# A change to a kernel

A Trainium2 kernel in Tile. Each change is traced through the code before it is run; then its result is given, and at the end why.

## The inputs

From the reference program:

~~~python
D_MODEL = 1024
BATCH = 1
SEQ = 256
DEPTH = 4
GRID_W = 64
CTX_LEN = 256
N_MIXERS = 3
N_HG = (DEPTH + 2) // 3
N_RW = (DEPTH + 1) // 3
N_MLA = DEPTH // 3
NORM_EPS = 1e-6
D_FF = 2816
FFN_CONV_W = 3
HG_HEADS = 8
HG_DK = D_MODEL // HG_HEADS
HG_DV = D_MODEL // HG_HEADS
HG_CHUNK = 64
RW_HEAD = 64
RW_HEADS = D_MODEL // RW_HEAD
RW_DECAY_LORA = 64
RW_AAA_LORA = 64
RW_GATE_LORA = 160
RW_LN_EPS = 64e-5
MLA_HEADS = 16
MLA_NOPE = 64
MLA_ROPE = 32
MLA_V = 64
MLA_Q_LORA = 256
MLA_KV_LORA = 256
MLA_SCALE = (MLA_NOPE + MLA_ROPE) ** -0.5
ROPE_BASE = 10000.0
Q_BLOCK = 128
kernel_name = 'hybrid_hgrn2_rwkv7_mla_prefix_trunk'
_first_inputs = setup_inputs
_narrow_inputs = setup_inputs
~~~

The reference program's inputs, by name, type and shape:

~~~text
x: float32 [1, 256, 1024]
c: float32 [1, 1024]
ctx: float32 [1, 256, 1024]
c_ctx: float32 [1024]
w_mod: float32 [4, 1024, 6144]
b_mod: float32 [4, 6144]
norm1: float32 [4, 1024]
norm2: float32 [4, 1024]
ffn_w_in: float32 [4, 1024, 5632]
ffn_conv: float32 [4, 3, 2816]
ffn_conv_b: float32 [4, 2816]
ffn_w_out: float32 [4, 2816, 1024]
hg_w_in: float32 [2, 1024, 5120]
hg_lb: float32 [2, 2, 1024]
hg_norm: float32 [2, 128]
hg_w_o: float32 [2, 1024, 1024]
rw_mu: float32 [1, 6, 1024]
rw_w_rkv: float32 [1, 3, 1024, 1024]
rw_w0: float32 [1, 2, 1024]
rw_w1: float32 [1, 2, 1024, 64]
rw_w2: float32 [1, 2, 64, 1024]
rw_a0: float32 [1, 2, 1024]
rw_a1: float32 [1, 2, 1024, 64]
rw_a2: float32 [1, 2, 64, 1024]
rw_g1: float32 [1, 1024, 160]
rw_g2: float32 [1, 160, 1024]
rw_k_k: float32 [1, 1024]
rw_k_a: float32 [1, 1024]
rw_r_k: float32 [1, 16, 64]
rw_ln_w: float32 [1, 1024]
rw_ln_b: float32 [1, 1024]
rw_w_o: float32 [1, 1024, 1024]
mla_w_dqkv: float32 [1, 1024, 544]
mla_q_norm: float32 [1, 256]
mla_kv_norm: float32 [1, 256]
mla_w_uq: float32 [1, 256, 1536]
mla_w_ukv: float32 [1, 256, 2048]
mla_w_o: float32 [1, 1024, 1024]
norm_f: float32 [1024]
~~~

## The kernel

This version passes the check below. Parts that the changes do not touch are left out, as marked.

~~~python
import math
from contextlib import ExitStack, nullcontext
import numpy as np
import concourse.bass as bass
import concourse.tile as tile
from concourse import mybir
from concourse.masks import make_identity
F32 = mybir.dt.float32
F32R = mybir.dt.float32r
AF = mybir.ActivationFunctionType
ALU = mybir.AluOpType
PSUM = bass.MemoryType.PSUM
P = 128
D = 1024
KT = D // P
NT = 512
CTX = 256
DEPTH = 4
DFF = 2816
FB = DFF // P
EPS = 1e-6
HG_MM = 3
HG_TR = 1
# ... lines 24 to 36 stand in the diff
RP_L = (1, 3, 5, 7)
RP_T2 = 5
RW_T2 = 6
RW_TAG = {"t": "ax", "s": "ax", "g": "ax", "m": "ax", "r": "ax"}
RW_N = {"ax": 4, "w": 2, "y": 1}
RW_STAGE = 112.9
RW_B = 1
RW_W = 1
RW_BO = 2
RW_VT = 1
# ... lines 47 to 52 stand in the diff
          ("DVE", "PE"): 0.2, ("DVE", "DVE"): 0.127, ("DVE", "Act"): 0.13, ("DVE", "Pool"): 0.1, ("DVE", "SP"): 1.3,
          ("Act", "PE"): 0.26, ("Act", "DVE"): 0.2, ("Act", "Act"): 0.143, ("Act", "Pool"): 0.2, ("Act", "SP"): 1.3,
          ("Pool", "PE"): 0.26, ("Pool", "DVE"): 0.2, ("Pool", "Act"): 0.2, ("Pool", "Pool"): 0, ("Pool", "SP"): 1.3,
          ("SP", "PE"): 0, ("SP", "DVE"): 0, ("SP", "Act"): 0, ("SP", "Pool"): 0, ("SP", "SP"): 0}
RW_COST = {"end": 0.01, "vload": (0.73, 1.2), "vhigh": 0.52, "vlow": 0.6, "vmm": (2.62, 0.0, 6144), "vkeep": 0.48, "vout": (0.73, 1.2),
# ... lines 58 to 60 left out
           "gather": (2.3, 1.0), "ones": 0.04, "iout": (5.3, 1.5), "pair": (1.07, 0.0, 256), "keepw": 0.4, "corner": 0.63, "bturn": 0.34,
# ... lines 62 to 106 left out
SEGS = [(0, 256), (256, 512)]
# ... lines 108 to 116 left out
    def tile(self, ring):
        return {"ring": ring, "left": 0, "end": 0.0}
    def add(self, engine, name, fn, deps=(), takes=(), uses=(), tag=None, cost=None):
# ... lines 120 to 130 left out
        free, live, ready, order = {}, {r: [] for r in self.rings}, [], []
# ... lines 132 to 198 left out
class Trunk:
    def __init__(self, tc, stack, a):
# ... lines 201 to 204 left out
        self.cst = stack.enter_context(tc.tile_pool(name="cst", bufs=1, reuse_waits="tile"))
        self.dr = stack.enter_context(tc.tile_pool(name="dr", bufs=2, space=bass.MemoryType.DRAM, reuse_waits="tile"))
# ... lines 207 to 213 stand in the diff
        self.pax = st.enter_context(self.tc.tile_pool(name="pax", bufs=ax, space=PSUM, reuse_waits="tile"))
    def psmm(self):
        return self.pmm.tile([P, NT], F32, tag="mm", name="mm")
    def psax(self, tag="ax", bufs=None):
        return self.pax.tile([P, NT], F32, tag=tag, name=tag, bufs=bufs)
    def consts(self):
        nc = self.nc
        self.ident = self.cst.tile([P, P], F32, name="ident")
        make_identity(nc, self.ident)
        self.ones = self.cst.tile([P, 2], F32, name="ones")
# ... lines 224 to 233 left out
        self.xT = [self.cst.tile([P, NT], F32, name=f"xT{k}") for k in range(KT)]
# ... lines 235 to 301 left out
        steps = self.mod(l, raw, psum1)
        for _ in range(5):
# ... lines 304 to 308 left out
        self.sc = self.cst.tile([P, KT, 32], F32, name="sc")
# ... lines 310 to 312 left out
    def mod_tiles(self, l):
        m = self.md.tile([P, 48, 2], F32, tag="mod", name="mod")
        g1 = self.md.tile([P, 16, 2], F32, tag="g1", name="g1")
        self.mods[l] = (m, g1)
    def mod_part(self, l, g, pt):
        nc = self.nc
        m, g1 = self.mods[l]
# ... lines 320 to 331 left out
    def mod(self, l, raw, psum=None):
        nc = self.nc
        psum = psum or self.psax
        self.mod_tiles(l)
        for g in range(3):
            ps = psum()
            for k in range(KT):
                if k % 2 == 0:
                    yield
                for i in range(4):
                    t = raw()
                    c0 = (4 * g + i) * NT
# ... lines 344 to 352 left out
    def mod_in_pool(self, l, st, bufs):
        mp = st.enter_context(self.tc.tile_pool(name="mp", bufs=bufs, reuse_waits="tile"))
        return self.mod(l, lambda: mp.tile([P, NT], F32, tag="mraw", name="mraw"))
    def split(self, pool, src, tag, eng_lo=None, n=NT):
        nc = self.nc
        hi = pool.tile([P, NT], F32R, tag=tag, name=tag + "h")
        lo = pool.tile([P, NT], F32R, tag=tag, name=tag + "l")
        nc.scalar.copy(hi, src)
        (eng_lo or nc.vector).tensor_tensor(out=lo, in0=src, in1=hi.bitcast(F32), op=ALU.subtract)
# ... lines 362 to 368 stand in the diff
            f = t.rearrange("p a b -> p (a b)")[:, :nk * nc_]
            return f.rearrange("p (a b) -> p a b", b=nc_)
        r, h, w = v(raw), v(hi), v(lo)
        nc.sync.dma_start(out=r, in_=ap)
        nc.scalar.copy(h, r)
        nc.vector.tensor_tensor(out=w, in0=r, in1=h.bitcast(F32), op=ALU.subtract)
        return h, w
    def presplit(self, st):
        nc, a = self.nc, self.a
        pool = st.enter_context(self.tc.tile_pool(name="pre", bufs=2, reuse_waits="tile"))
        self.pre = {}
        for n, w in (("k", a["rw_w_rkv"][0, 1]), ("r", a["rw_w_rkv"][0, 0]), ("v", a["rw_w_rkv"][0, 2]), ("o", a["rw_w_o"][0])):
            self.pre[n] = self.dr.tile([P, 2, KT, D], F32, tag=f"pre{n}", name=f"pre{n}", bufs=1)
            for k in range(KT):
                for c in (slice(0, NT), slice(NT, D)):
                    raw = pool.tile([P, NT], F32, tag="praw", name="praw", bufs=1)
# ... lines 385 to 392 left out
    def mm3(self, ps, wh, wl, xh, xl, start, stop):
        nc = self.nc
        nc.tensor.matmul(ps, lhsT=wh, rhs=xh, start=start, stop=False)
        nc.tensor.matmul(ps, lhsT=wh, rhs=xl, start=False, stop=False)
        nc.tensor.matmul(ps, lhsT=wl, rhs=xh, start=False, stop=stop)
    def dense2(self, wap, c0, k0, xs, sl):
        v = wap.rearrange("(k p) n -> p k n", p=P)
        nk = len(xs)
        ps = [self.psmm(), self.psmm()]
        for ks in range(0, nk, 4):
            ke = min(ks + 4, nk)
            wh, wl = self.weights(v[:, k0 + ks:k0 + ke, c0:c0 + 256], ke - ks, 256)
            for k in range(ks, ke):
                for b in range(2):
                    self.mm3(ps[b][:, sl], wh[:, k - ks, b * P:(b + 1) * P], wl[:, k - ks, b * P:(b + 1) * P],
                             xs[k][0][:, sl], xs[k][1][:, sl], k == 0, k == nk - 1)
        return ps
    def dense1(self, wap, c0, k0, xs, sl):
        v = wap.rearrange("(k p) n -> p k n", p=P)
        nk = len(xs)
        ps = self.psmm()
        wh, wl = self.weights(v[:, k0:k0 + nk, c0:c0 + P], nk, P)
# ... lines 415 to 417 left out
    def rsqrt(self, src, shape, scale, eps):
        nc = self.nc
        v, r, t = (self.sm.tile(shape, F32, tag=f"rs{i}{shape[1]}", name=f"rs{i}") for i in range(3))
        nc.vector.tensor_scalar(out=v, in0=src, scalar1=scale, scalar2=eps, op0=ALU.mult, op1=ALU.add)
        nc.scalar.activation(r, v, AF.Ln)
        nc.scalar.activation(r, r, AF.Exp, scale=-0.5)
        nc.vector.tensor_tensor(out=t, in0=r, in1=r, op=ALU.mult)
        nc.vector.scalar_tensor_tensor(out=t, in0=t, scalar=-0.5, in1=v, op0=ALU.mult, op1=ALU.mult)
        nc.vector.scalar_tensor_tensor(out=r, in0=t, scalar=1.5, in1=r, op0=ALU.add, op1=ALU.mult)
        return r
    def table(self, name="natural_log_exp_and_others"):
        self.tc.keep_in_program_order(self.nc.scalar.preload_act_table_set(name))
    def rstd(self, src, n, scale, eps, segtiles, ps=("ax", None), t2=("t2", None)):
        nc = self.nc
        st = self.psax(*ps)
        lo, hi = segtiles[0] * P, (segtiles[-1] + 1) * P
        sqs = []
        for k, t in enumerate(src):
            sq = self.t2(*t2)
            nc.scalar.activation(sq[:, lo:hi], t[:, lo:hi], AF.Square)
            if len(src) == 8 and k not in (0, 4, 7):
                acc = sqs[-1]
                (nc.gpsimd if k < 4 else nc.vector).tensor_tensor(out=acc[:, lo:hi], in0=acc[:, lo:hi], in1=sq[:, lo:hi], op=ALU.add)
            else:
                sqs.append(sq)
        for k, sq in enumerate(sqs):
            for j in segtiles:
                nc.tensor.matmul(st[:, j:j + 1], lhsT=sq[:, j * P:(j + 1) * P], rhs=self.ones[:, 0:1],
                                 start=(k == 0 and j == segtiles[0]),
                                 stop=(k == len(sqs) - 1 and j == segtiles[-1]))
        j0, j1 = segtiles[0], segtiles[-1] + 1
        rr = self.rsqrt(st[:, j0:j1], [P, j1 - j0], scale, eps)
        bc = self.psax(*ps)
        for j in segtiles:
            nc.tensor.transpose(bc[:, j * P:(j + 1) * P], rr[:, j - j0:j - j0 + 1].to_broadcast([P, P]), self.ident)
        return bc
    def norm_mod(self, l, w, segs, pool, tag, tiles=None, ps=("ax", None)):
        nc = self.nc
        self.table()
        m, g1 = self.mods[l]
        toks = [j for s in segs for j in (2 * s, 2 * s + 1)]
        bc = self.rstd(self.xT, D, 1.0 / D, EPS, toks, ps)
        out = []
        for k in range(KT):
            xn = self.t2()
            if tiles is not None:
                nc.vector.tensor_tensor(out=xn, in0=self.xT[k], in1=bc, op=ALU.mult)
                for s in segs:
                    sl = slice(*SEGS[s])
                    nc.scalar.activation(tiles[k][:, sl], xn[:, sl], AF.Identity, scale=g1[:, 8 * w + k, s:s + 1], bias=m[:, 24 * w + k, s:s + 1])
                out.append(tiles[k])
                continue
            hi = pool.tile([P, NT], F32R, tag=tag, name=tag + "h")
            lo = pool.tile([P, NT], F32R, tag=tag, name=tag + "l")
            for s in segs:
                sl = slice(*SEGS[s])
                sh = m[:, 24 * w + k, s:s + 1]
                nc.vector.scalar_tensor_tensor(out=xn[:, sl], in0=self.xT[k][:, sl], scalar=g1[:, 8 * w + k, s:s + 1],
                                               in1=bc[:, sl], op0=ALU.mult, op1=ALU.mult)
                nc.scalar.activation(hi[:, sl], xn[:, sl], AF.Identity, bias=sh)
                nc.vector.scalar_tensor_tensor(out=lo[:, sl], in0=xn[:, sl], scalar=sh, in1=hi[:, sl].bitcast(F32),
# ... lines 479 to 484 stand in the diff
        nc = self.nc
        m, _ = self.mods[l]
        for s in segs:
            sl = slice(*SEGS[s])
            nc.vector.scalar_tensor_tensor(out=self.xT[n][:, sl], in0=ps[:, sl], scalar=m[:, which * 8 + n, s:s + 1],
                                           in1=self.xT[n][:, sl], op0=ALU.mult, op1=ALU.add)
# ... lines 491 to 512 left out
    def sigm(self, src, sl, t2=("t2", None)):
# ... lines 514 to 518 left out
    def silu(self, src, sl, t2=("t2", None)):
        nc = self.nc
        l = self.sigm(src, sl, t2)
        nc.scalar.activation(l[:, sl], l[:, sl], AF.Exp, scale=-1.0)
        nc.vector.tensor_tensor(out=l[:, sl], in0=l[:, sl], in1=src[:, sl], op=ALU.mult)
        return l
    def hgrn(self, l, j, segs, start=None):
        nc, a = self.nc, self.a
        sl = slice(SEGS[segs[0]][0], SEGS[segs[-1]][1])
        allt = slice(0, NT)
# ... lines 529 to 535 stand in the diff
            self.tp = st.enter_context(self.tc.tile_pool(name="ht", bufs=HG_T2, reuse_waits="tile"))
            sp = st.enter_context(self.tc.tile_pool(name="hs", bufs=16, reuse_waits="tile"))
            it = [hp.tile([P, D], F32, name=f"it{q}") for q in range(4)]
            nxt = iter(()) if start is None else self.start(
# ... lines 540 to 548 stand in the diff
                    for k in range(2):
                        for q in range(4):
                            ts = slice(q * P, (q + 1) * P)
                            hh, hl = h[k0 + k]
                            first, last = k0 + k == 0, k0 + k == KT - 1
                            nc.tensor.matmul(ps[q], lhsT=hh[:, ts], rhs=wh[:, k], start=first, stop=False)
                            nc.tensor.matmul(ps[q], lhsT=hh[:, ts], rhs=wl[:, k], start=False, stop=False)
                            nc.tensor.matmul(ps[q], lhsT=hl[:, ts], rhs=wh[:, k], start=False, stop=last)
                for q in range(4):
                    nc.scalar.copy(it[q][:, n0:n0 + NT], ps[q])
# ... lines 559 to 569 left out
            def gates(hd):
                q = self.silu(self.dense1(W, hd * P, 0, h, sl), sl)
                kf, lf = [], []
                for d in range(2):
# ... lines 574 to 578 left out
                    if j > 0:
# ... lines 580 to 582 left out
                        nc.scalar.activation(L, L, AF.Ln, scale=om, bias=lb)
# ... lines 584 to 586 left out
            os_ = []
            pre = gates(0)
            for hd in range(8):
                cur = pre
                if hd < 7:
                    pre = gates(hd + 1)
# ... lines 593 to 605 stand in the diff
        nc.scalar.activation(t[:, sl], o[:, sl], AF.Identity, scale=self.col("hg_norm", j))
        nc.vector.tensor_tensor(out=t[:, sl], in0=t[:, sl], in1=g[:, sl], op=ALU.mult)
        bc = self.rstd([o], P, 1.0 / P, EPS, list(range(sl.start // P, 4)), ("rd", HG_RD), ("rd", 4))
        nc.vector.tensor_tensor(out=t[:, sl], in0=t[:, sl], in1=bc[:, sl], op=ALU.mult)
        hi = pool.tile([P, NT], F32R, tag="oh", name="oh", bufs=16)
        lo = pool.tile([P, NT], F32R, tag="oh", name="ol", bufs=16)
        nc.scalar.copy(hi[:, sl], t[:, sl])
        nc.vector.tensor_tensor(out=lo[:, sl], in0=t[:, sl], in1=hi[:, sl].bitcast(F32), op=ALU.subtract)
        return hi, lo
    def hg_prep(self, j, q, kk, lf, sp, c_lo):
# ... lines 616 to 618 left out
        for d in range(2):
# ... lines 620 to 622 left out
            src = lf[d]
# ... lines 624 to 654 left out
    def hg_scan(self, hd, pre, it, att_m, am_bd, sp, c_lo):
        nc = self.nc
        qe, pe, kT, kq = pre
        nb = 4 - c_lo // 2
# ... lines 659 to 691 left out
        S = [{}, {}]
        orders = [list(range(8)), [3, 2, 1, 0, 7, 6, 5, 4]]
        for d in range(2):
            cur = None
            od = orders[d]
            for i, c in enumerate(od[:-1]):
# ... lines 698 to 702 left out
                new = sp.tile([P, P], F32, tag="S", name="S")
# ... lines 704 to 708 left out
                S[d][od[i + 1]] = new
        o = self.psax("at", HG_AT)
        ops = []
        for blk in range(c_lo // 2, 4):
            ops.append((2 * blk, it[blk][:, hs], am[:, blk, :]))
        for d in range(2):
            for c in range(c_lo, 8):
                if c in S[d]:
                    ops.append((c, S[d][c], qe[d][:, c * 64:c * 64 + 64]))
# ... lines 718 to 723 stand in the diff
        with ExitStack() as st:
            rk = st.enter_context(tc.tile_pool(name="rk", bufs=1, side="right", reuse_waits="tile"))
            r, k, v, x = (self.dr.tile([KT, P, NT], F32, tag=f"rw{n}", name=f"rw{n}", bufs=1) for n in "rkvx")
            xg = [[rk.tile([P, NT], F32R, name=f"xg{d}{i}") for i in range(2)] for d in range(2)]
            so = [rk.tile([P if i < 2 else 96, NT], F32R, name=f"so{i}") for i in range(3)]
            wg = self.dr.tile([P, 8, D], F32, tag="wg", name="wg", bufs=1)
            wo = self.dr.tile([P, 3, D], F32, tag="wo", name="wo", bufs=1)
# ... lines 731 to 748 left out
            with tc.tile_pool(name="zp", bufs=1, reuse_waits="tile") as zp:
# ... lines 750 to 755 left out
            sv = st.enter_context(ExitStack())
            pv = sv.enter_context(tc.tile_pool(name="pv", bufs=16, reuse_waits="tile"))
            with ExitStack() as s1:
                xv = self.rw_project(l, s1, pv, r, k, xg, so, wg, wo, rn, sel, hone)
            with ExitStack() as s2:
                self.rw_scan(l, s2, sv, zd, rows_of, xv, r, k, v, x, xg, so, wg, wo, rn, sel, half, kc, hone)
    def rw_project(self, l, st, pv, r, k, xg, so, wg, wo, rn, sel, hone):
        nc, a, tc = self.nc, self.a, self.tc
        self.open_w(st)
# ... lines 765 to 771 stand in the diff
            h3, d3 = (t.rearrange("p (s t) -> p s t", t=256) for t in (h[i], d))
            if i in RP_D:
# ... lines 774 to 777 left out
                continue
# ... lines 779 to 783 left out
        sl = slice(0, NT)
        def mix(j):
            xs = []
# ... lines 787 to 792 left out
        def two(n, k0, n0):
            _, hi, lo = (t.rearrange("p (a b) -> p a b", b=NT) if t is not None else t for t in self.wtiles(False))
# ... lines 795 to 797 left out
        def dense4(name, xs, done, nxt):
            for n0 in range(0, D, NT):
# ... lines 800 to 802 left out
                for k0 in range(0, KT, 2):
                    wh, wl = two(name, k0, n0)
# ... lines 805 to 812 left out
        def lora(ap, m, xs):
            raw, hi, lo = self.wtiles()
# ... lines 815 to 852 left out
        xs = mix(1)
        ps = lora(both(a["rw_w1"][0]), P, xs)
# ... lines 855 to 867 left out
        xs = dense4("k", mix(2), done_k, 4)
# ... lines 869 to 877 left out
        ps = self.psax()
# ... lines 879 to 882 left out
        ps = lora(both(a["rw_a1"][0]), P, xs)
# ... lines 884 to 886 left out
        xs = mix(5)
# ... lines 888 to 903 left out
        g1 = a["rw_g1"][0].rearrange("(k p) n -> p k n", p=P)
        ps = lora([(0, P, g1[:, :, :P])], P, xs)
        t = self.t2("kp", 6)
        nc.scalar.activation(t, ps, AF.Tanh, scale=0.5)
# ... lines 908 to 910 left out
        ps = lora([(32 * i, 32, g1[:, :, P:]) for i in range(3)], 96, xs)
# ... lines 912 to 917 left out
    def rw_scan(self, l, st, sv, zd, rows_of, xv, dr_, dk, dv, dx, xg, so, wg, wo, rn, sel, half, kc, hone):
# ... lines 919 to 923 left out
        tp = st.enter_context(tc.tile_pool(name="st", bufs=RW_T2, side="right", reuse_waits="tile"))
        bp = st.enter_context(tc.tile_pool(name="sb", bufs=4, side="right", reuse_waits="tile"))
        sp = st.enter_context(tc.tile_pool(name="ss", bufs=4, side="right", reuse_waits="tile"))
        c1 = st.enter_context(tc.tile_pool(name="sc", bufs=1, side="right", reuse_waits="tile"))
        vp = sv.enter_context(tc.tile_pool(name="vp", bufs=2, reuse_waits="tile"))
        late = {}
        def lp():
            if not late:
                sv.close()
                late["p"] = st.enter_context(tc.tile_pool(name="sl", bufs=2, reuse_waits="tile"))
# ... lines 934 to 958 left out
            x = tp.tile([P, NT], F32, tag="t2", name="t2")[:, :P]
# ... lines 960 to 969 left out
        def t2():
            return tp.tile([P, NT], F32, tag="t2", name="t2")
# ... lines 972 to 982 left out
        J = [{} for _ in range(8)]
# ... lines 984 to 990 left out
        def scaled(n, res):
# ... lines 992 to 1010 left out
                    nc.tensor.matmul(g["bc"][:, halves[s]], lhsT=sel[:, 2 * (p0 + s):2 * (p0 + s) + 2].rearrange("p a b -> p (a b)"), rhs=rn[:, ts], start=True, stop=True)
# ... lines 1012 to 1041 left out
            def x(d, i):
                if not i:
                    res[d]["X"] = bp.tile([P, 8, 2, 64], F32, tag="X", name="X")
                X = res[d]["X"]
# ... lines 1046 to 1063 left out
                t = g["ks"] = res[0]["bo"] = lp().tile([P, NT], F32, tag="bo", name="bo", bufs=RW_BO)
# ... lines 1065 to 1086 left out
            t, kk = tile_of(S), tile_of("t2")
# ... lines 1088 to 1092 left out
                    t, e[d, i] = tile_of(S), tile_of("t2")
# ... lines 1094 to 1105 left out
                kas[d] = tile_of("t2")
# ... lines 1107 to 1119 left out
            kh = tile_of("t2")
            j["khigh"] = job("Act", "high", khigh, [j["rk"]], [kh], [ks])
            kl = tile_of("t2")
# ... lines 1123 to 1125 left out
        def products(n, res):
            g, j = {}, J[n]
            def product(d, c0):
# ... lines 1129 to 1132 left out
                X, B = res[d]["X"], Bs[d][n % RW_B]
# ... lines 1134 to 1192 left out
                    res[d]["S"] = lp().tile([P, 8, 2, 64], F32, tag="S", name="S", bufs=2)
# ... lines 1194 to 1197 left out
                    nc.gpsimd.tensor_copy(res[d]["S"][HR[h], 0:8:4, h], late["fin"][HR[h], d, p0:p0 + 2])
# ... lines 1199 to 1210 left out
            def step(t):
                x, m = res[0]["inv"], 15 - t
                w = sp.tile([P, 64], F32, tag="itmp", name="itmp", bufs=2)[:, :t * m].rearrange("p (s c) -> p s c", c=m)
                nc.vector.tensor_tensor(out=w, in0=x[:, :t, t:t + 1].to_broadcast([P, t, m]), in1=x[:, t:t + 1, t + 1:].to_broadcast([P, t, m]), op=ALU.mult)
                nc.vector.tensor_tensor(out=x[:, :t, t + 1:], in0=x[:, :t, t + 1:], in1=w, op=ALU.add)
# ... lines 1216 to 1327 left out
                sc = g["sc", d] = lp().tile([P, 2, 64], F32, tag=f"sc{d}", name="sc", bufs=1)
# ... lines 1329 to 1374 left out
                            nc.vector.scalar_tensor_tensor(out=o, in0=src, scalar=pc[q, i:i + 1], in1=g["sc", d][q, s], op0=ALU.mult, op1=ALU.add)
# ... lines 1376 to 1436 left out
                nc.gpsimd.tensor_tensor(out=g["sl"], in0=g["sq"], in1=g["sh"].bitcast(F32), op=ALU.subtract)
# ... lines 1438 to 1467 left out
                g["hi"] = lp().tile([P, NT], F32R, tag="oh", name="oh", bufs=1)
                nc.scalar.copy(g["hi"], g["t"])
            def low():
                g["lo"] = lp().tile([P, NT], F32R, tag="ol", name="ol", bufs=1)
                nc.gpsimd.tensor_tensor(out=g["lo"], in0=g["t"], in1=g["hi"].bitcast(F32), op=ALU.subtract)
# ... lines 1473 to 1484 left out
                    late["acc"] = lp().tile([P, 4, NT], F32, tag="acc", name="acc", bufs=1)
# ... lines 1486 to 1542 left out
                t = tile_of("t2")
# ... lines 1544 to 1578 left out
        def modulation(layers):
# ... lines 1580 to 1583 left out
                t = g["raw", u] = sp.tile([P, 4, 256], F32, tag="mraw", name="mraw", bufs=1)
# ... lines 1585 to 1591 left out
                    nc.tensor.matmul(g["ps"][32 * c:32 * c + 32, halves[f]], lhsT=self.sc[:, k, :], rhs=g["raw", u][:, c], start=k == 0 and f == 0,
                                     stop=k == KT - 1 and f == 1, tile_position=(0, 32 * c))
            def keep():
# ... lines 1595 to 1606 left out
                t = tile_of("mraw")
# ... lines 1608 to 1631 left out
    def perm_split(self, hi, lo, raw, base, dst, nk):
        nc = self.nc
        def v(t, c, b):
            return t[:, :, c:c + 32].rearrange("p k (a b i) -> p k a b i", a=2, b=2)[:, :, :, b, :]
        for b in range(2):
# ... lines 1637 to 1643 stand in the diff
        sl = slice(0, NT)
# ... lines 1645 to 1651 stand in the diff
            sp = st.enter_context(self.tc.tile_pool(name="ms", bufs=8, reuse_waits="tile"))
            rope = hp.tile([P, NT], F32, name="rope")
# ... lines 1654 to 1663 stand in the diff
                    t = self.t2()
                    nc.scalar.activation(t, ps[b], AF.Identity, scale=self.col(nm, b))
                    nc.vector.tensor_tensor(out=t, in0=t, in1=bc, op=ALU.mult)
                    xs.append(self.split(ap2(hp, 8), t, "lat"))
                lat.append(xs)
            cq, ckv = lat
            raw, hi, lo = self.wtiles()
            r3 = raw[:, :KT * 96].rearrange("p (k c) -> p k c", c=96)
# ... lines 1672 to 1689 left out
            def group(h0):
                raw, qh, ql = self.wtiles()
# ... lines 1692 to 1697 left out
                wh, wl = self.weights(ukv[:, :, h0 * P:h0 * P + 512], 2, 512)
                for q in range(4):
                    ps = self.psax("pt", ML_PT)
                    ts = slice(q * P, (q + 1) * P)
                    for k in range(2):
# ... lines 1703 to 1705 left out
                        nc.tensor.matmul(o3, lhsT=xh[:, ts], rhs=v[0], start=k == 0, stop=False)
                        nc.tensor.matmul(o3, lhsT=xh[:, ts], rhs=v[1], start=False, stop=False)
                        nc.tensor.matmul(o3, lhsT=xl[:, ts], rhs=v[0], start=False, stop=k == 1)
                    (nc.vector.tensor_copy if q % 2 else nc.scalar.copy)(vt[q][:, h0 * 64:h0 * 64 + 256], ps[:, :256])
                return h4, l4, wh, wl
            def probs(hd, w):
                h4, l4, wh, wl = w
                i = hd % 4
# ... lines 1714 to 1720 stand in the diff
                    self.mm3(ps, wh[:, k, i * P:(i + 1) * P], wl[:, k, i * P:(i + 1) * P], ckv[k][0], ckv[k][1], k == 0, k == 1)
                key = kt[hd % 4]
                nc.scalar.copy(key[:64], ps[:64])
                pb = []
                for q in range(4):
                    n = CTX if q < 2 else NT
                    sc = self.psax("sc", ML_SC)
                    nc.tensor.matmul(sc[:, :n], lhsT=q_s[:, q * P:(q + 1) * P], rhs=key[:, :n], start=True, stop=True)
# ... lines 1729 to 1735 stand in the diff
                    nc.vector.tensor_scalar(out=p[:, :n], in0=p[:, :n], scalar1=sm, scalar2=None, op0=ALU.mult)
                    pb.append(p)
                return pb
            def turned(pb):
                pt = []
                for kk in range(3):
                    ps = self.psax("pt", ML_PT)
# ... lines 1743 to 1749 left out
            def attended(hd, pts):
# ... lines 1751 to 1759 left out
                return self.split(ap2(hp, 16), t, "h")
            os_, pbs, pts = [], [], []
            for hd in range(16 + ML_LAG):
# ... lines 1763 to 1766 left out
                d = hd - ML_LAG
                if d >= 0:
# ... lines 1769 to 1776 stand in the diff
        n = ns * 256
        conv = self.off["ffn_conv"] + l * 3 * FB
        cb = self.off["ffn_conv_b"] + l * FB
        def seg3(t):
            return t[:, sl].rearrange("p (s t) -> p s t", t=256)
# ... lines 1782 to 1792 stand in the diff
            for j0, j1 in ((0, 12), (12, 22)):
                us = []
# ... lines 1795 to 1801 stand in the diff
                        c = self.t2()
                        nc.scalar.activation(c[:, sl], pa[b][:, sl], AF.Identity, bias=self.prm[:, cb + j + b:cb + j + b + 1], scale=w[1])
                        c3, p3 = seg3(c), seg3(pa[b])
# ... lines 1805 to 1807 left out
                        nc.scalar.activation(s[:, sl], c[:, sl], AF.Silu)
                        ss.append(s)
# ... lines 1810 to 1823 stand in the diff
    def final(self):
        nc = self.nc
        out = self.a["out"]
# ... lines 1827 to 1834 stand in the diff
                nc.vector.scalar_tensor_tensor(out=xn[:, CTX:], in0=self.xT[k][:, CTX:], scalar=self.col("norm_f", k), in1=bc[:, CTX:],
                                               op0=ALU.mult, op1=ALU.mult)
                for j in range(2):
                    ps = self.psax()
                    nc.tensor.transpose(ps[:, :P], xn[:, CTX + j * P:CTX + (j + 1) * P], self.ident)
# ... lines 1840 to 1842 left out
class ap2:
    def __init__(self, pool, bufs):
        self.pool, self.bufs = pool, bufs
    def tile(self, shape, dt, tag, name):
        return self.pool.tile(shape, dt, tag=tag, name=name, bufs=self.bufs)
# ... lines 1848 to 1862 left out
    return {"rope": t, "sel": sel}
def trunk(tc, **a):
# ... lines 1865 to 1879 stand in the diff
_INS = ["x", "c", "ctx", "c_ctx", "w_mod", "b_mod", "norm1", "norm2", "ffn_w_in", "ffn_conv", "ffn_conv_b", "ffn_w_out", "hg_w_in",
        "hg_lb", "hg_norm", "hg_w_o", "rw_mu", "rw_w_rkv", "rw_w0", "rw_w1", "rw_w2", "rw_a0", "rw_a1", "rw_a2", "rw_g1", "rw_g2",
        "rw_k_k", "rw_k_a", "rw_r_k", "rw_ln_w", "rw_ln_b", "rw_w_o", "mla_w_dqkv", "mla_q_norm", "mla_kv_norm", "mla_w_uq",
        "mla_w_ukv", "mla_w_o", "norm_f"]
# ... lines 1884 to 1891 left out
    for name, table in extra().items():
# ... lines 1893 to 1900 left out
~~~

## The check

Each version is built for the chip and then run in the instruction-level simulator with its race detector on. The run must end, and the outputs must be finite and agree with the reference within bounds. A version can fail by a data race, a semaphore race, a deadlock, NaN or inf, wrong values, a read of memory that it has not written, or a refusal by the build. The simulator fills memory that was never written with NaN and refuses most reads of bytes that still belong to an earlier tile. Tile gives a tile its slot at its first write; tiles of one tag take their slots in the order in which the code first writes them, while other ready work may be reordered; a deadlock over slots is found when the kernel is built.

## Change 1, to the kernel above

~~~diff
--- before.py
+++ after.py
@@ -24,13 +24,12 @@
 HG_AT = 1
 HG_S = 2
 HG_RD = 1
-HG_T2 = 14
+HG_T2 = 12
 HG_A = 6
 ML_MM = 4
 ML_SC = 2
 ML_PT = 1
 ML_O = 1
-ML_P = 10
 ML_LAG = 1
 RP_X = 32
 RP_D = (2, 4, 6)
@@ -47,6 +46,7 @@
 RW_RO = 3
 RW_G2 = 1
 RW_OW = 2
+FF_U = 32
 RW_VW = 2
 RW_M = 40
 RW_LAT = {("PE", "PE"): 0, ("PE", "DVE"): 0.2, ("PE", "Act"): 0.2, ("PE", "Pool"): 0.2, ("PE", "SP"): 1.3,
@@ -207,7 +207,8 @@
         self.md = stack.enter_context(tc.tile_pool(name="md", bufs=4, reuse_waits="tile"))
         self.sm = stack.enter_context(tc.tile_pool(name="sm", bufs=2, reuse_waits="tile"))
         self.mods = {}
-    def open_w(self, st):
+    def open_w(self, st, raw=4):
+        self.wraw = raw
         self.wp = st.enter_context(self.tc.tile_pool(name="wp", bufs=3, reuse_waits="tile"))
     def open_ps(self, st, mm=4, ax=4):
         self.pmm = st.enter_context(self.tc.tile_pool(name="pmm", bufs=mm, space=PSUM, reuse_waits="tile"))
@@ -362,7 +363,7 @@
         return hi, lo
     def weights(self, ap, nk, nc_):
         nc = self.nc
-        raw = self.wp.tile([P, 4, 256], F32, tag="wraw", name="wraw", bufs=4)
+        raw = self.wp.tile([P, 4, 256], F32, tag="wraw", name="wraw", bufs=self.wraw)
         hi = self.wp.tile([P, 4, 256], F32R, tag="whi", name="whi")
         lo = self.wp.tile([P, 4, 256], F32R, tag="wlo", name="wlo")
         def v(t):
@@ -479,6 +480,109 @@
                                                op0=ALU.add, op1=ALU.subtract)
             out.append((hi, lo))
         return out
+    def open_n(self, st):
+        self.nq = st.enter_context(self.tc.tile_pool(name="nq", bufs=1, reuse_waits="tile"))
+        self.tail = None
+    def settle(self, l, which, n, src, segs, last):
+        nc = self.nc
+        m, _ = self.mods[l]
+        sl = slice(SEGS[segs[0]][0], SEGS[segs[-1]][1])
+        x = self.xT[n]
+        for s in segs:
+            q = slice(*SEGS[s])
+            nc.vector.scalar_tensor_tensor(out=x[:, q], in0=src(s), scalar=m[:, which * 8 + n, s:s + 1], in1=x[:, q], op0=ALU.mult, op1=ALU.add)
+        if n == 0 and "acc" not in self.sq:
+            self.sq["acc"] = self.nq.tile([P, NT], F32, tag="acc", name="acc", bufs=1)
+        if n == 0:
+            nc.scalar.activation(self.sq["acc"][:, sl], x[:, sl], AF.Square)
+            return
+        if last:
+            if n not in self.sq:
+                self.sq[n] = self.nq.tile([P, NT], F32, tag="sq", name="sq", bufs=2)
+            nc.scalar.activation(self.sq[n][:, sl], x[:, sl], AF.Square)
+            return
+        t = self.nq.tile([P, NT], F32, tag="sq", name="sq", bufs=2)
+        nc.scalar.activation(t[:, sl], x[:, sl], AF.Square)
+        a = self.sq["acc"]
+        nc.vector.tensor_tensor(out=a[:, sl], in0=a[:, sl], in1=t[:, sl], op=ALU.add)
+    def norm_stat(self, segs, psum):
+        nc = self.nc
+        toks = [j for s in segs for j in (2 * s, 2 * s + 1)]
+        st = psum()
+        for i, (k, sq) in enumerate(self.sq.items()):
+            for j in toks:
+                nc.tensor.matmul(st[:, j:j + 1], lhsT=sq[:, j * P:(j + 1) * P], rhs=self.ones[:, 0:1], start=(i == 0 and j == toks[0]),
+                                 stop=(i == len(self.sq) - 1 and j == toks[-1]))
+        return self.rsqrt(st[:, toks[0]:toks[-1] + 1], [P, len(toks)], 1.0 / D, EPS)
+    def norm_spread(self, rr, segs, psum):
+        bc = psum()
+        j0 = 2 * segs[0]
+        for j in range(j0, 2 * segs[-1] + 2):
+            self.nc.tensor.transpose(bc[:, j * P:(j + 1) * P], rr[:, j - j0:j - j0 + 1].to_broadcast([P, P]), self.ident)
+        return bc
+    def norm_tail(self, l, w, h, s, psum):
+        nc = self.nc
+        m, g1 = self.mods[l]
+        rr = self.norm_stat([s], psum[0])
+        yield
+        bc = self.norm_spread(rr, [s], psum[-1])
+        sl = slice(*SEGS[s])
+        for k in range(KT):
+            hi, lo = h[k]
+            xn = self.nq.tile([P, 256], F32, tag="xn", name="xn", bufs=2)
+            sh = m[:, 24 * w + k, s:s + 1]
+            nc.vector.scalar_tensor_tensor(out=xn, in0=self.xT[k][:, sl], scalar=g1[:, 8 * w + k, s:s + 1], in1=bc[:, sl], op0=ALU.mult, op1=ALU.mult)
+            nc.scalar.activation(hi[:, sl], xn, AF.Identity, bias=sh)
+            nc.vector.scalar_tensor_tensor(out=lo[:, sl], in0=xn, scalar=sh, in1=hi[:, sl].bitcast(F32), op0=ALU.add, op1=ALU.subtract)
+    def norm_tiles(self):
+        return [tuple(self.nq.tile([P, NT], F32R, tag="h", name="h" + n, bufs=16) for n in "hl") for _ in range(KT)]
+    def leave(self, l, which, segs, nxt, blocks, psum):
+        nl, nw = nxt
+        self.table()
+        h = self.norm_tiles() if nw is not None else None
+        first = iter(())
+        for s in segs:
+            for done in blocks(s):
+                for n, src in done:
+                    self.settle(l, which, n, lambda _: src, [s], n >= KT - 2)
+                next(first, None)
+            for _ in first:
+                pass
+            if s != segs[-1]:
+                first = self.norm_tail(nl, nw, h, s, psum) if nw is not None else iter([self.rr.append(self.norm_stat([s], psum[0]))])
+        if nw is None:
+            self.rr.append(self.norm_stat([segs[-1]], psum[0]))
+        self.next = h
+        self.tail = (lambda psum: self.norm_tail(nl, nw, h, segs[-1], psum)) if nw is not None else None
+    def dense2s(self, wap, c0, k0, xs, segs, step, ps=None):
+        v = wap.rearrange("(k p) n -> p k n", p=P)
+        nk = len(xs)
+        g = []
+        for ks in range(0, nk, 4):
+            ke = min(ks + 4, nk)
+            g.append((ks, ke, *self.weights(v[:, k0 + ks:k0 + ke, c0:c0 + 256], ke - ks, 256)))
+        for s in segs:
+            sl = slice(*SEGS[s])
+            p = [self.psmm(), self.psmm()] if ps is None else ps
+            for ks, ke, wh, wl in g:
+                for k in range(ks, ke):
+                    for b in range(2):
+                        self.mm3(p[b][:, sl], wh[:, k - ks, b * P:(b + 1) * P], wl[:, k - ks, b * P:(b + 1) * P],
+                                 xs[k][0][:, sl], xs[k][1][:, sl], k == 0, k == nk - 1)
+                if ke < nk:
+                    yield None
+            yield p
+    def arrive(self, wap, c0, segs, psum):
+        tail = self.tail(psum)
+        ps = [self.psmm(), self.psmm()]
+        if len(segs) == 1:
+            for _ in tail:
+                pass
+        for _ in self.dense2s(wap, c0, 0, self.next, segs, None, ps):
+            next(tail, None)
+        for _ in tail:
+            pass
+        return ps
     def t2(self, tag="t2", bufs=None):
         return self.tp.tile([P, NT], F32, tag=tag, name=tag, bufs=bufs)
     def residual(self, l, which, n, ps, segs):
@@ -529,7 +633,7 @@
         c_lo = sl.start // 64
         W = a["hg_w_in"][j]
         with ExitStack() as st:
-            self.open_w(st)
+            self.open_w(st, 3)
             self.open_ps(st, HG_MM, 1)
             hp = st.enter_context(self.tc.tile_pool(name="ha", bufs=1, reuse_waits="tile"))
             self.reset = self.resets(hp, (0, 1))
@@ -540,9 +644,30 @@
                 start, lambda: hp.tile([P, NT], F32R, tag="oh", name="mraw", bufs=16).bitcast(F32), it,
                 lambda: self.psax("at", HG_AT), lambda: self.psax("S", HG_S))
             next(nxt, None)
-            h = self.norm_mod(l, 0, [0, 1], ap2(hp, 16), "h", ps=("rd", HG_RD))
             v = W.rearrange("(k p) n -> p k n", p=P)
-            for n0 in range(0, D, NT):
+            wide = [(0, NT), (NT, NT)]
+            if self.tail is None:
+                h = self.norm_mod(l, 0, [0, 1], ap2(self.nq, 16), "h", ps=("rd", HG_RD))
+            else:
+                h, tail = self.next, self.tail([lambda: self.psax("rd", HG_RD), lambda: self.psax("at", HG_AT)])
+                wide = [(NT, NT)]
+                for n0 in (0, 256):
+                    ps = [self.psmm() for _ in range(HG_MM)] + [self.psax("S", HG_S) for _ in range(4 - HG_MM)]
+                    g = [self.weights(v[:, k0:k0 + 4, D + n0:D + n0 + 256], 4, 256) for k0 in (0, 4)]
+                    for s in range(2):
+                        for i, (wh, wl) in enumerate(g):
+                            for k in range(4):
+                                for q in (2 * s, 2 * s + 1):
+                                    ts = slice(q * P, (q + 1) * P)
+                                    hh, hl = h[4 * i + k]
+                                    first, last = 4 * i + k == 0, 4 * i + k == KT - 1
+                                    nc.tensor.matmul(ps[q][:, :256], lhsT=hh[:, ts], rhs=wh[:, k], start=first, stop=False)
+                                    nc.tensor.matmul(ps[q][:, :256], lhsT=hh[:, ts], rhs=wl[:, k], start=False, stop=False)
+                                    nc.tensor.matmul(ps[q][:, :256], lhsT=hl[:, ts], rhs=wh[:, k], start=False, stop=last)
+                            next(tail, None)
+                        for q in (2 * s, 2 * s + 1):
+                            nc.scalar.copy(it[q][:, n0:n0 + 256], ps[q][:, :256])
+            for n0, _ in wide:
                 ps = [self.psmm() for _ in range(HG_MM)] + [self.psax("S", HG_S) for _ in range(4 - HG_MM)]
                 for k0 in range(0, KT, 2):
                     wh, wl = self.weights(v[:, k0:k0 + 2, D + n0:D + n0 + NT], 2, NT)
@@ -593,13 +718,49 @@
                 g = self.silu(self.dense1(W, 2 * D + hd * P, 0, h, sl), sl, ("g", 2))
                 o = self.hg_scan(hd, cur, it, att_m, am_bd, sp, c_lo)
                 os_.append(self.hg_read(j, o, g, sl, hp))
-            for h0, h1 in ((0, HG_A), (HG_A, 8)):
-                self.out_proj(l, a["hg_w_o"][j], h0, os_[h0:h1], sl, segs)
+            self.out_proj(l, a["hg_w_o"][j], 0, os_[:HG_A], sl, segs)
+            self.last_few(l, 2, a["hg_w_o"][j], HG_A, os_[HG_A:], segs, (l, 1), [lambda: self.psax("rd", HG_RD), lambda: self.psax("at", HG_AT)],
+                          lambda u: self.psmm() if u < 3 else self.psax("S", HG_S))
     def out_proj(self, l, wap, k0, xs, sl, segs):
         for nb in range(0, KT, 2):
             ps = self.dense2(wap, nb * P, k0, xs, sl)
             for b in range(2):
                 self.residual(l, 2, nb + b, ps[b], segs)
+    def last_pairs(self, l, which, wap, k0, xs, sl, segs, nxt, psum, step=None):
+        self.sq = {}
+        self.rr = []
+        for nb in range(0, KT - 2, 2):
+            if step:
+                step()
+            ps = self.dense2(wap, nb * P, k0, xs, sl)
+            for b in range(2):
+                self.settle(l, which, nb + b, lambda s, b=b: ps[b][:, slice(*SEGS[s])], segs, False)
+        steps = self.dense2s(wap, (KT - 2) * P, k0, xs, segs, None)
+        def blocks(s):
+            for p in steps:
+                if p is None:
+                    yield ()
+                    continue
+                yield [(KT - 2 + b, p[b][:, slice(*SEGS[s])]) for b in range(2)]
+                return
+        self.leave(l, which, segs, nxt, blocks, psum)
+    def last_few(self, l, which, wap, k0, xs, segs, nxt, psum, banks):
+        self.sq = {}
+        self.rr = []
+        v = wap.rearrange("(k p) n -> p k n", p=P)
+        nk = len(xs)
+        g = [self.weights(v[:, k0:k0 + nk, c0:c0 + NT], nk, NT) for c0 in (0, NT)]
+        def blocks(s):
+            sl = slice(*SEGS[s])
+            for u in range(4):
+                ps = banks(u)
+                wh, wl = g[u // 2]
+                for b in range(2):
+                    c = slice((2 * (u % 2) + b) * P, (2 * (u % 2) + b + 1) * P)
+                    for k in range(nk):
+                        self.mm3(ps[:, 256 * b:256 * b + 256], wh[:, k, c], wl[:, k, c], xs[k][0][:, sl], xs[k][1][:, sl], k == 0, k == nk - 1)
+                yield [(2 * u + b, ps[:, 256 * b:256 * b + 256]) for b in range(2)]
+        self.leave(l, which, segs, nxt, blocks, psum)
     def hg_read(self, j, o, g, sl, pool):
         nc = self.nc
         t = self.t2("rd", 4)
@@ -718,6 +879,17 @@
         for i, (c, lt, rh) in enumerate(ops):
             nc.tensor.matmul(o[:, c * 64:c * 64 + rh.shape[1]], lhsT=lt, rhs=rh, start=(i == 0), stop=(i == len(ops) - 1))
         return o
+    def norm_whole(self, l, tiles):
+        nc = self.nc
+        m, g1 = self.mods[l]
+        for s in range(2):
+            sl = slice(*SEGS[s])
+            bc = self.norm_spread(self.rr[s], [s], self.psax)
+            for k in range(KT):
+                xn = self.t2()
+                nc.vector.tensor_tensor(out=xn[:, sl], in0=self.xT[k][:, sl], in1=bc[:, sl], op=ALU.mult)
+                nc.scalar.activation(tiles[k][:, sl], xn[:, sl], AF.Identity, scale=g1[:, k, s:s + 1], bias=m[:, k, s:s + 1])
+        return tiles
     def rwkv(self, l, segs):
         nc, a, tc = self.nc, self.a, self.tc
         sl = slice(0, NT)
@@ -765,7 +937,7 @@
         self.open_ps(st)
         self.tp = st.enter_context(tc.tile_pool(name="pt", bufs=RP_T2, reuse_waits="tile"))
         pp = st.enter_context(tc.tile_pool(name="pa", bufs=1, reuse_waits="tile"))
-        h = self.norm_mod(l, 0, [0, 1], None, None, tiles=[pp.tile([P, NT], F32, name=f"ph{i}") for i in range(KT)])
+        h = self.norm_whole(l, [pp.tile([P, NT], F32, name=f"ph{i}") for i in range(KT)])
         dx = []
         for i in range(KT):
             d = pp.tile([P, NT], F32, name=f"dx{i}")
@@ -1637,7 +1809,7 @@
             nc.scalar.copy(v(hi, dst, b), v(raw, base, 1 - b))
             nc.vector.tensor_tensor(out=v(lo, dst, b), in0=v(raw, base, 1 - b), in1=v(hi.bitcast(F32), dst, b), op=ALU.subtract)
     def wtiles(self, raw=True):
-        return (self.wp.tile([P, 1024], F32, tag="wraw", name="wraw", bufs=4) if raw else None, self.wp.tile([P, 1024], F32R, tag="whi", name="whi"),
+        return (self.wp.tile([P, 1024], F32, tag="wraw", name="wraw", bufs=self.wraw) if raw else None, self.wp.tile([P, 1024], F32R, tag="whi", name="whi"),
                 self.wp.tile([P, 1024], F32R, tag="wlo", name="wlo"))
     def mla(self, l, segs):
         nc, a = self.nc, self.a
@@ -1645,7 +1817,7 @@
         W = a["mla_w_dqkv"][0]
         scale = (64 + 32) ** -0.5
         with ExitStack() as st:
-            self.open_w(st)
+            self.open_w(st, 3)
             self.open_ps(st, ML_MM, 1)
             hp = st.enter_context(self.tc.tile_pool(name="ma", bufs=1, reuse_waits="tile"))
             self.tp = st.enter_context(self.tc.tile_pool(name="mt", bufs=4, reuse_waits="tile"))
@@ -1654,10 +1826,14 @@
             nc.scalar.dma_start(out=rope, in_=a["rope"])
             sel = hp.tile([P, P], F32, name="sel")
             nc.scalar.dma_start(out=sel, in_=a["sel"])
-            h = self.norm_mod(l, 0, [0, 1], ap2(hp, 16), "h", ps=("sc", ML_SC))
+            sc = [lambda: self.psax("sc", ML_SC)]
             lat = []
             for w, nm in ((0, "mla_q_norm"), (1, "mla_kv_norm")):
-                ps = self.dense2(W, 256 * w, 0, h, sl)
+                if w:
+                    ps = self.dense2(W, 256 * w, 0, h, sl)
+                else:
+                    ps = self.arrive(W, 0, segs, sc)
+                    h = self.next
                 bc = self.rstd(ps, 256, 1.0 / 256, EPS, [0, 1, 2, 3], ("sc", ML_SC))
                 xs = []
                 for b in range(2):
@@ -1714,7 +1890,7 @@
                 ps = self.psmm()
                 for k in range(2):
                     self.mm3(ps, h4[:, k * 4 + i], l4[:, k * 4 + i], cq[k][0], cq[k][1], k == 0, k == 1)
-                q_s = self.t2("q", 2)
+                q_s = self.nq.tile([P, NT], F32R, tag="h", name="q", bufs=16).bitcast(F32)
                 nc.vector.tensor_tensor(out=q_s, in0=ps, in1=rope, op=ALU.mult)
                 ps = self.psmm()
                 for k in range(2):
@@ -1729,7 +1905,7 @@
                     mx = sp.tile([P, 1], F32, tag="mx", name="mx")
                     nc.vector.reduce_max(mx, sc[:, :n], axis=mybir.AxisListType.X)
                     nc.vector.tensor_scalar(out=mx, in0=mx, scalar1=-scale, scalar2=None, op0=ALU.mult)
-                    p = self.t2("p", ML_P)
+                    p = self.nq.tile([P, NT], F32R, tag="h", name="p", bufs=16).bitcast(F32)
                     sm = sp.tile([P, 1], F32, tag="sm", name="sm")
                     nc.scalar.activation(p[:, :n], sc[:, :n], AF.Exp, bias=mx, scale=scale, accum_out=sm)
                     nc.vector.reciprocal(sm, sm)
@@ -1769,8 +1945,8 @@
                     pts.append(turned(pbs[d]))
                     if d % 2:
                         os_.append(attended(d - 1, pts[d - 1:]))
-            self.out_proj(l, a["mla_w_o"][0], 0, os_, sl, segs)
-    def ffn(self, l, segs, mod=None, pre=False):
+            self.last_pairs(l, 2, a["mla_w_o"][0], 0, os_, sl, segs, (l, 1), sc)
+    def ffn(self, l, segs, mod=None, pre=False, nxt_norm=None):
         nc, a = self.nc, self.a
         sl = slice(SEGS[segs[0]][0], SEGS[segs[-1]][1])
         ns = len(segs)
@@ -1782,11 +1958,15 @@
         with ExitStack() as st:
             self.open_w(st)
             self.open_ps(st)
-            nxt = iter(()) if mod is None else self.mod_in_pool(mod, st, 8)
+            nxt = iter(()) if mod is None else self.mod_in_pool(mod, st, 4 if pre else 8)
             spl = self.presplit(st) if pre else iter(())
             ap = st.enter_context(self.tc.tile_pool(name="fa", bufs=1, reuse_waits="tile"))
             self.tp = st.enter_context(self.tc.tile_pool(name="ft", bufs=8, reuse_waits="tile"))
-            h = self.norm_mod(l, 1, segs, ap2(ap, 16), "h")
+            ax = [self.psax]
+            if self.tail is None:
+                h = self.norm_mod(l, 1, segs, ap2(self.nq, 16), "h")
+            else:
+                h = self.next
             def steps(n):
                 for _ in range(n):
                     next(spl, None)
@@ -1795,7 +1975,10 @@
                 for j in range(j0, j1, 2):
                     next(nxt, None)
                     steps(4)
-                    pa = self.dense2(a["ffn_w_in"][l], j * P, 0, h, sl)
+                    if j or self.tail is None:
+                        pa = self.dense2(a["ffn_w_in"][l], j * P, 0, h, sl)
+                    else:
+                        pa = self.arrive(a["ffn_w_in"][l], 0, segs, ax)
                     ss = []
                     for b in range(2):
                         w = [self.prm[:, conv + i * FB + j + b:conv + i * FB + j + b + 1] for i in range(3)]
@@ -1810,14 +1993,22 @@
                     pv = self.dense2(a["ffn_w_in"][l], DFF + j * P, 0, h, sl)
                     for b in range(2):
                         nc.vector.tensor_tensor(out=ss[b][:, sl], in0=ss[b][:, sl], in1=pv[b][:, sl], op=ALU.mult)
-                        hi = ap.tile([P, NT], F32R, tag="u", name="uh", bufs=34)
-                        lo = ap.tile([P, NT], F32R, tag="u", name="ul", bufs=34)
+                        hi = ap.tile([P, NT], F32R, tag="u", name="uh", bufs=FF_U)
+                        lo = ap.tile([P, NT], F32R, tag="u", name="ul", bufs=FF_U)
                         nc.scalar.copy(hi[:, sl], ss[b][:, sl])
                         nc.vector.tensor_tensor(out=lo[:, sl], in0=ss[b][:, sl], in1=hi[:, sl].bitcast(F32), op=ALU.subtract)
                         us.append((hi, lo))
-                for nb in range(0, KT, 2):
+                def step():
                     next(nxt, None)
                     steps(3)
+                if j0:
+                    self.last_pairs(l, 5, a["ffn_w_out"][l], j0, us, sl, segs, nxt_norm, ax, step)
+                    for g in (nxt, spl):
+                        for _ in g:
+                            pass
+                    continue
+                for nb in range(0, KT, 2):
+                    step()
                     ps = self.dense2(a["ffn_w_out"][l], nb * P, j0, us, sl)
                     for b in range(2):
                         self.residual(l, 5, nb + b, ps[b], segs)
@@ -1827,8 +2018,7 @@
         with ExitStack() as st:
             self.tp = st.enter_context(self.tc.tile_pool(name="et", bufs=8, reuse_waits="tile"))
             op = st.enter_context(self.tc.tile_pool(name="eo", bufs=1, reuse_waits="tile"))
-            self.table()
-            bc = self.rstd(self.xT, D, 1.0 / D, EPS, [2, 3])
+            bc = self.norm_spread(self.rr[0], [1], self.psax)
             ot = [op.tile([P, D], F32, name=f"ot{j}") for j in range(2)]
             for k in range(KT):
                 xn = self.t2()
@@ -1865,15 +2055,21 @@
     with ExitStack() as stack:
         t = Trunk(tc, stack, a)
         t.consts()
+        keep = ExitStack()
+        t.open_n(keep)
         for l in range(DEPTH):
             segs = [0, 1] if l < DEPTH - 1 else [1]
+            before = l + 1 < DEPTH and (l + 1) % 3 == 1
             if l % 3 == 0:
                 t.hgrn(l, l // 3, segs, None if l in t.mods else l)
             elif l % 3 == 1:
+                keep.close()
                 t.rwkv(l, segs)
+                t.open_n(keep)
             else:
                 t.mla(l, segs)
-            t.ffn(l, segs, l + 1 if l + 1 < DEPTH and l + 1 not in t.mods else None, (l + 1) % 3 == 1 and l + 1 < DEPTH)
+            t.ffn(l, segs, l + 1 if l + 1 < DEPTH and l + 1 not in t.mods else None, before, (l + 1, None if before or l + 1 == DEPTH else 0))
+        keep.close()
         with ExitStack() as st:
             t.open_ps(st)
             t.final()
~~~

### Trace

1. The diff in order.
- Constants: HG_T2 14→12, ML_P removed, FF_U = 32.
- `open_w(st, raw=4)`, `weights`, `wtiles`: the "wraw" count becomes `self.wraw`.
- New pool "nq": "acc" 1, "sq" 2, "xn" 2, "h" 16. New helpers `settle`, `norm_stat`, `norm_spread`, `norm_tail`, `norm_tiles`, `leave`, `dense2s`, `arrive`.
- `hgrn`: raw 3; "h" comes from nq; a 256-wide first pass when a tail exists; the closing projection is split into `out_proj` and `last_few`.
- `last_pairs`, `last_few`, `norm_whole` are added; `rwkv` reads `self.rr`.
- `mla`: raw 3, `arrive`, q and p take tag "h", `last_pairs` closes.
- `ffn`: mraw 4 or 8, u 32, `arrive`, `last_pairs`.
- `final` uses `self.rr[0]`; `trunk` opens and closes nq around `rwkv`.

2. Is space at risk in `hgrn`? One [P, 512] F32 tile is 2 KiB per partition. Moving "h" is neutral. nq adds acc 2, sq 4, xn 4·256·2 = 2 KiB, so 8 KiB. Two fewer "t2" tiles give 4 KiB, and one fewer 4 KiB wraw gives 4 KiB. The sum is zero. In `mla`, q 4 KiB, p 20 KiB and wraw 4 KiB go away against 8 KiB added. In `ffn`, u gives back 4 KiB and the `pre` layer's mraw another 8 KiB; non-`pre` layers grow by 4 KiB but have no presplit pool. The full total cannot be formed from the printed lines.

3. Who writes `self.next` and `self.tail` before they are read? Layer 0 `hgrn` starts with tail None from `open_n`, so `norm_mod` runs. `last_few` calls `leave` with nxt (0, 1), which makes `norm_tiles()` and sets a tail for segment 1. `ffn(0)` has j = 0 and a tail, so it calls `arrive`. Its segment order is 0 then 1; `next(tail)` runs twice during the segment 0 steps (ks = 0 yields None, ks = 4 yields p), so the tail has written hi and lo of segment 1 before the segment 1 matmuls are traced. That closes.

4. Is `rr` right for `rwkv`? `before` is true at l = 0, so nw is None. After segment 0, `first = iter([self.rr.append(...)])` evaluates the append at once, and the last segment appends the second. `norm_whole` reads `rr[0]`, `rr[1]` of [P, 2] from `sm`, which outlives nq. The "rs" tags with 2 buffers hold both. Layer 3 has segs [1], so `rr[0]` is segment 1, as `final` wants.

5. PSUM groups in `last_few`: `ps[:, 256 * b:256 * b + 256]` puts two groups in one bank. The b loop is outside k, so group b = 0 finishes before b = 1 issues its start. The PSUM page says a start clears bits and not data, and nothing adds to group 0 afterwards. Values survive. The weights list has two entries of 2·512 = 1024 elements against three "whi" slots; fine.

6. `dense2s` with nk = 10: ks = 0, 4, 8 gives three live whi/wlo pairs against bufs=3. They are all released after the last segment, and nothing else asks for a fourth while they are needed. Closed.

7. Now the "sq" slots, first under `last_pairs`. n = 0 squares into acc; n = 1..5 each take a temporary from `self.nq.tile([P, NT], F32, tag="sq", name="sq", bufs=2)` and add it to acc, over both segments at once (`settle(..., segs, False)`). Then `leave` handles only n = 6, 7 per segment. `self.sq[6]` and `self.sq[7]` take the two slots, are kept through segment 1, and no temporary is requested between. That path is clean.

8. The same under `last_few`, layer 0, segs [0, 1]. Here `blocks(s)` yields all of n = 0..7 for each segment. Call the slots A and B.
- Segment 0: n = 1 → A, 2 → B, 3 → A, 4 → B, 5 → A, each released after its add. n = 6: `if n not in self.sq` makes sq[6] in B. n = 7: sq[7] in A.
- Segment 1: n = 0 squares into the other half of acc. n = 1: `last` is `n >= KT - 2`, false, so a fresh "sq" tile t1' is requested. Both slots are held by sq[6] and sq[7].

9. Can either be released before t1' is written? In segment 1, n = 6 finds 6 in `self.sq` and writes `self.sq[6][:, sl]` again; n = 7 likewise. The segment 1 `norm_stat` then reads both, so their last accessors are the matmuls of `norm_stat([1])`. A release depends on all accessors of the tile.

10. Could reordering rescue it? The segment 1 squares of n = 6 and 7 need no new "sq" slot: their PSUM comes from `banks(3)`, tag "S". So they could run early. The reads are different. `norm_stat` walks the dict in insertion order: "acc", 6, 7. For acc it issues the start=True matmul into `st[:, j:j + 1]`; the matmuls of 6 and 7 accumulate onto the same columns and must follow it. The acc matmul reads acc's segment 1 half, after `tensor_tensor(out=a[:, sl], in0=a[:, sl], in1=t[:, sl])` for n = 1..5. Those adds need t1'. The cycle is: t1' slot → release of sq[6] or sq[7] → its `norm_stat` matmul → acc matmul → add of t1' → t1'. No other ready work breaks it, since the tag has exactly two slots.

11. Is this path really taken with two segments? `segs = [0, 1] if l < DEPTH - 1`, and layer 0 satisfies `l % 3 == 0`, so `hgrn` ends in `last_few(..., segs, (l, 1), ...)`. `self.sq = {}` is reset on entry to `last_few`, not per segment. Layer 3 has one segment and would escape, but layer 0 comes first.

12. Remaining places. q and p share the 16 "h" slots in `mla`; the 16 input tiles are last read by the latent and key projections, whose lines are partly left out. The GpSimd engine gets no new PSUM operand; the new arithmetic is on Vector and Scalar, with at most one PSUM tensor input each.

13. Weighing: the only fault established is the slot cycle on tag "sq" in layer 0. It holds on every schedule and would be found while slots are allocated, before any simulation. A space refusal is the one rival and the sums in step 2 make it unlikely. The forecast is a deadlock found at build.

Verdict before the run: it deadlocks (chance of passing: 4 in 100).

### Result

The version deadlocked.

~~~text
DeadlockException: Deadlock detected!
Tile sq_4035 (needed by I-4036, InstActivation from kernel.py::505) is waiting for a slot of tag 'sq' (without tag= or offset=, a tile's tag is its name) of pool 'nq' (bufs=2); all of that tag's slots are held by sq_4014, sq_4017.
Tile mraw_4468 (needed by I-4469, InstDMACopy from kernel.py::345) is waiting for a slot of tag 'mraw' (without tag= or offset=, a tile's tag is its name) of pool 'mp' (bufs=4); all of that tag's slots are held by mraw_4456, mraw_4459, mraw_4462, mraw_4465.
Tile whi_4417 (needed by I-4420, InstTensorCopy from kernel.py::374) is waiting for a slot of tag 'whi' (without tag= or offset=, a tile's tag is its name) of pool 'wp' (bufs=3); all of that tag's slots are held by whi_4214, whi_4220, whi_4387.
Tile wraw_4618 (needed by I-4621, InstDMACopy from kernel.py::373) is waiting for a slot of tag 'wraw' (without tag= or offset=, a tile's tag is its name) of pool 'wp' (bufs=4); all of that tag's slots are held by wraw_4416, wraw_4514, wraw_4544, wraw_4588.
If the tiles on a line above must be live at the same time, raise bufs= for their tag or give some of them another tag.
  line 2093, in kernel: with _tile.TileContext(nc, schedule_with_timeline_sim=True) as tc:
~~~

## Trying a fix

Steps 7 to 11 found this fault. `sq_4035`, wanted by the Square in `settle`, is segment 1's temporary; `sq_4014` and `sq_4017` are the kept tiles for n = 6 and 7. The `mraw`, `whi` and `wraw` lines likely follow from it. Segment 1's temporaries need a slot beside the two kept tiles; half-width "xn" supplies it without space.

~~~diff
--- before.py
+++ after.py
@@ -502,8 +502,10 @@
             nc.scalar.activation(self.sq[n][:, sl], x[:, sl], AF.Square)
             return
-        t = self.nq.tile([P, NT], F32, tag="sq", name="sq", bufs=2)
-        nc.scalar.activation(t[:, sl], x[:, sl], AF.Square)
         a = self.sq["acc"]
-        nc.vector.tensor_tensor(out=a[:, sl], in0=a[:, sl], in1=t[:, sl], op=ALU.add)
+        for s in segs:
+            q = slice(*SEGS[s])
+            t = self.nq.tile([P, 256], F32, tag="xn", name="xn", bufs=2)
+            nc.scalar.activation(t, x[:, q], AF.Square)
+            nc.vector.tensor_tensor(out=a[:, q], in0=a[:, q], in1=t, op=ALU.add)
     def norm_stat(self, segs, psum):
         nc = self.nc
~~~

Only the two kept tiles now use "sq". Each temporary in "xn" is released by its own add, and each "xn" tile of `norm_tail` by the `lo` instruction traced before the next request, so sharing two slots closes no cycle. The pool nq keeps its size. The remaining risk is a fault hidden behind the deadlock: a space total or a slot cycle in a later layer resting on left-out lines. Chance of passing: 72 in 100.

The patched version passed the check.

The pass confirms that moving the temporaries off "sq" clears the cycle and that the layers and space behind it hold; the patched version was not run on a chip. The patch cures the fault. It gives up one 512-wide Square and add per temporary in two-segment calls, now two of 256 each, and lets temporaries compete with `norm_tail` for the two "xn" slots.

## Why change 1 failed

A slot frees only after all accessors of its tile. That rule is Tile's own; tiles still to be read must not hold every slot of their tag while those reads wait for another tile of the tag that is still waiting for a slot. Before the change, `rstd` took its squares from "t2" after the residuals. It kept three of eight, and a passing square was live beside at most two of them, so three slots were enough, and even the "t2" count of 4 in `mla` had room for that.

On a chip. The build stops while the instructions are being ordered, so no program exists and nothing reaches a chip.

The trace in hindsight. The deciding steps are 8 to 10, which follow the two slots into segment 1. Step 2 is false for `mla` in "against 8 KiB added": it carries "Moving "h" is neutral" over from `hgrn`, where that was said. There `attended` still splits into `ap2(hp, 16)` under "h", so the 16 tiles in nq add 32 KiB. The sum is 40 KiB added against 4 + 20 + 4 = 28 removed, a growth of 12 KiB. Step 13 calls a space refusal unlikely on the strength of these sums, which for `mla` do not support it. The patched version has the same growth and builds, which settles the space doubt. Step 12 rests partly on left-out lines for the "h" slots; the pass of the patched version settles it for this check.

To carry over. When a change keeps tiles of a tag alive for longer, look in every caller for short-lived tiles of that same tag that are requested between the first write and the last read of the kept ones and that this read waits for. Beside the kept tiles they need a slot for each that must be live at one time. A caller with a different loop order needs its own count.
